# A change to a kernel

A Trainium2 kernel in raw Bass. Each change is traced through the code before it is run; then its result is given, and at the end why.

## The inputs

From the reference program:

~~~python
D_MODEL = 1024
BATCH = 1
SEQ = 2048
DEPTH = 2
DEC_BATCH = 1
DEC_SEQ = 64
PAST_LEN = 1024
CHUNK = 64
Q_BLOCK = 128
EPS = 1e-6
ROPE_BASE = 10000.0
MLA_HEADS = 8
QK_NOPE = 64
QK_ROPE = 32
V_HEAD = 64
Q_LORA = 384
KV_LORA = 256
M_HEADS = 4
M_DK = 64
M_DV = 128
G_HEADS = 8
G_DK = 128
G_DV = 128
CONV_W = 4
MIX_A = MLA_HEADS * V_HEAD + M_HEADS * M_DV
MIX_C = G_HEADS * G_DV
G_CONV_CH = 2 * G_HEADS * G_DK + G_HEADS * G_DV
IN_A_SIZES = (Q_LORA, KV_LORA, QK_ROPE, M_HEADS * M_DK, M_HEADS * M_DK, M_HEADS * M_DV,
              M_HEADS, M_HEADS, M_HEADS * M_DV, MIX_A)
IN_C_SIZES = (G_CONV_CH, G_HEADS, G_HEADS, MIX_C)
IN_A_DIM = sum(IN_A_SIZES)
IN_C_DIM = sum(IN_C_SIZES)
kernel_name = 'hybrid_mla_mlstm_gdn_stream_step'
~~~

## The kernel

This version passes the check below. Parts that the changes do not touch are left out, as marked.

~~~python
from contextlib import ExitStack
import concourse.bass as bass
from concourse import mybir
F32 = mybir.dt.float32
ALU = mybir.AluOpType
ACT = mybir.ActivationFunctionType
AXX = mybir.AxisListType.X
P = 128
D = 1024
SEQ = 2048
DEC = 64
PAST = 1024
KD = D // P
NT = SEQ // P
# ... lines 15 to 21 left out
GH, GD, GC = 8, 128, 3072
# ... lines 23 to 31 left out
class Chain:
    def __init__(self, eng, sem, per_round=0):
        self.eng, self.sem, self.n, self.base, self.k = eng, sem, per_round, 0, 0
    def round(self, t):
        assert self.k in (0, self.n), (self.k, self.n)
        self.base, self.k = t * self.n, 0
    def link(self, ins):
        self.k += 1
        ins.then_inc(self.sem, 1)
        self.eng.wait_ge(self.sem, self.base + self.k)
# ... lines 42 to 53 left out
        self.nc, self.K, self.layer = nc, K, layer
# ... lines 55 to 63 left out
    def load(self, sp, w, b):
        sp.dma_start(self.gate[:, :], b[2 * D:3 * D].partition_broadcast(2)).then_inc(self.bias_in, 16)
        for j in range(3):
            sp.dma_start(self.w[j][:, :, :], w[:, j * D:(j + 1) * D].rearrange("(k p) n -> p k n", p=P)).then_inc(self.w_in[j], 16)
# ... lines 68 to 88 left out
        nc, K, ch, mt = self.nc, self.K, Chain(dve, self.own), self.mt
# ... lines 90 to 104 left out
        ch.link(nc.vector.tensor_tensor(K["scale"][:, self.layer, :, :], mt[:, 8:16, :],
                                        K["cols"][:, g0:g0 + 8].unsqueeze(2).broadcast_to([P, 8, 2]), ALU.mult))
def setup(nc, io, sc, K):
    with ExitStack() as ctx:
        def sb(name, shape):
            return ctx.enter_context(nc.sbuf_tensor(name, shape, F32))
# ... lines 111 to 116 left out
        consts_in, vec_in, bcast_in, cols_done, cols_out, silu_t, silu_done, own, zeroed, zero_set, pad_stored = (
            nc.alloc_semaphore(f"p0_{n}") for n in
            ("consts_in", "vec_in", "bcast_in", "cols_done", "cols_out", "silu_t", "silu_done", "own", "zeroed",
             "zero_set", "pad_stored"))
# ... lines 121 to 185 left out
        for dst, c0 in ((wk, 0), (wv, DN)):
            sp.dma_start(dst[:, k, :].rearrange("p (h d) -> p h d", d=DN),
                         w[k * P:(k + 1) * P, :, c0:c0 + DN]).then_inc(loaded, 16)
def project_a(nc, io, sc, K):
    with ExitStack() as ctx:
        def sb(name, shape):
            return ctx.enter_context(nc.sbuf_tensor("a_" + name, shape, F32))
        def sem(name):
            return nc.alloc_semaphore("a_" + name)
# ... lines 195 to 201 left out
        junk = sb("junk", [P, D])
# ... lines 203 to 210 left out
        qT = sb("qT", [DQ, H, P])
        kT = sb("kT", [DQ, H, P])
# ... lines 213 to 216 left out
        pst = [ctx.enter_context(nc.psum_tensor(f"a_pst{i}", [P, 4, P], F32)) for i in range(2)]
# ... lines 218 to 232 left out
        act_own, dve_own = sem("act_own"), sem("dve_own")
# ... lines 234 to 298 left out
            def claim(name, t):
                b, c = slot(name, t)
                if later(c - 1):
                    pe.wait_ge(freed[b], c - 1)
                return bank[b], filled[b]
# ... lines 304 to 386 left out
            def take(name, t):
                b, c = slot(name, t)
                act.wait_ge(filled[b], c)
                return bank[b], freed[b]
# ... lines 391 to 455 left out
            def take(name, t):
                b, c = slot(name, t)
                dve.wait_ge(filled[b], c)
                return bank[b], freed[b]
# ... lines 460 to 529 left out
def project_past(nc, io, sc, K):
    with ExitStack() as ctx:
        def sb(name, shape):
            return ctx.enter_context(nc.sbuf_tensor("b_" + name, shape, F32))
        def sem(name):
            return nc.alloc_semaphore("b_" + name)
# ... lines 536 to 540 left out
        kT = sb("kT", [DQ, H, PAST])
        v = sb("v", [P, NP, H * DV])
        mod = Modulation(nc, ctx, K, "b_", 1)
        pst, psr, psv, psk = (ctx.enter_context(nc.psum_tensor(f"b_ps{i}", [P, 512], F32)) for i in range(4))
# ... lines 545 to 606 left out
def attend(nc, io, sc, K):
    with ExitStack() as ctx:
        def sb(name, shape):
            return ctx.enter_context(nc.sbuf_tensor("c_" + name, shape, F32))
        def sem(name):
            return nc.alloc_semaphore("c_" + name)
        HALF = 8
        kT = sb("kT", [DQ, H, SEQ + DEC])
# ... lines 615 to 620 left out
        sums = [sb(f"sums{u}", [P, H, 2]) for u in range(2)]
# ... lines 622 to 626 left out
        pst = [ctx.enter_context(nc.psum_tensor(f"c_pst{i}", [P, 4, P], F32)) for i in range(2)]
# ... lines 628 to 634 left out
        scored, expd, part_max, row_max, masked = (
            sem(n) for n in ("scored", "expd", "part_max", "row_max", "masked"))
# ... lines 637 to 644 left out
        tiles = {t: -(-keys[t] // P) for t in order}
# ... lines 646 to 728 left out
            def scores(s):
                t, h = head(s)
                n, k = rows(t), at(t)
                if t == TS:
                    pe.wait_ge(s_keys_in[h], 32)
                elif h == 0 and t % 4 == 0:
                    pe.wait_ge(keys_in[t // 4], 16)
                if h == 0:
                    pe.wait_ge(q_in[k % 2], 16 * (k // 2 + 1))
                for i in range(pieces[t]):
                    if before_at[s, i]:
                        pe.wait_ge(expd, before_at[s, i])
                    c0, c1 = i * HALF * P, min((i + 1) * HALF * P, keys[t])
                    for a in range(c0, c1, 512):
                        b = min(a + 512, c1)
                        o = place[s, i] * HALF * P + a - c0
                        mm = nc.tensor.matmul(ps[:n, o:o + b - a], q[k % 2][:, h, :n],
                                              kT[:, h, col0[t] + a:col0[t] + b], start=True, stop=True)
                    mm.then_inc(scored, 1)
# ... lines 748 to 888 left out
def mlstm(nc, io, sc, K):
    with ExitStack() as ctx:
        def sb(name, shape):
            return ctx.enter_context(nc.sbuf_tensor("m_" + name, shape, F32))
        def sem(name):
            return nc.alloc_semaphore("m_" + name)
        w_out = sb("w_out", [P, KD, D])
        gate = sb("gate", [P, 2, D])
        qk = [sb(f"qk{u}", [P, 512]) for u in range(2)]
# ... lines 898 to 913 left out
        sq = sb("sq", [P, MH, P])
        ex = [sb(f"ex{u}", [P, 16]) for u in range(2)]
        qT = sb("qT", [MK, MH, P])
        kT = sb("kT", [MK, MH, P])
# ... lines 918 to 937 left out
        ident, upto, after, negm, ones = (K["consts"][:, j, :] for j in (0, 1, 2, 4, 6))
# ... lines 939 to 949 left out
        def claim(pe, name, t):
            b, c = at(name, t)
            if later(c - 1):
                pe.wait_ge(freed[b], c - 1)
            return bank[b], filled[b]
        def take(eng, name, t):
            b, c = at(name, t)
            eng.wait_ge(filled[b], c)
            return bank[b], freed[b]
        def used(eng, name, t):
            b, c = at(name, t)
            eng.wait_ge(freed[b], c)
# ... lines 962 to 1139 left out
        def _(act):
# ... lines 1141 to 1144 left out
            def split_heads(dst, o, n, free, scale=1.0):
                nc.scalar.activation(dst[:, 0:MH:2, :n], by_head(o[0:MK, 0:2 * P], n), ACT.Copy, scale=scale)
                nc.scalar.activation(dst[:, 1:MH:2, :n], by_head(o[MK:P, 0:2 * P], n), ACT.Copy,
                                     scale=scale).then_inc(free, 1)
# ... lines 1149 to 1159 left out
            def body(t, u, i, nxt):
# ... lines 1161 to 1166 left out
                for h in range(MH):
                    ins = nc.scalar.activation(e[:n, h, :n], e[:n, h, :n], ACT.Exp, bias=g[u][:n, h:h + 1])
# ... lines 1169 to 1176 left out
        def _(dve):
# ... lines 1178 to 1209 left out
            def residual(t, u, half):
# ... lines 1211 to 1218 left out
                ins = nc.vector.tensor_tensor(xo[:n, c], xo[:n, c], x[u][:n, c], ALU.add)
# ... lines 1220 to 1289 left out
def project_c(nc, io, sc, K):
    with ExitStack() as ctx:
        def sb(name, shape):
            return ctx.enter_context(nc.sbuf_tensor("d_" + name, shape, F32))
        def sem(name):
            return nc.alloc_semaphore("d_" + name)
        NB = GC // P
        W = 4 * P
# ... lines 1298 to 1301 left out
        hT = [sb(f"hT{u}", [P, KD, W]) for u in range(2)]
        past = [sb(f"past{s}", [P, 3, NB]) for s in range(2)]
        prow = sb("prow", [3 * NB, P])
        xb = [sb(f"xb{u}", [P, 3 + W]) for u in range(2)]
# ... lines 1306 to 1312 stand in the diff
        pst = [ctx.enter_context(nc.psum_tensor(f"d_pst{i}", [P, 4, P], F32)) for i in range(2)]
        bank = [ctx.enter_context(nc.psum_tensor(f"d_bank{i}", [P, 512], F32)) for i in range(3)]
        tok = [ctx.enter_context(nc.psum_tensor(f"d_tok{i}", [P, 4, P], F32)) for i in range(2)]
        psc = ctx.enter_context(nc.psum_tensor("d_psc", [P, 512], F32))
        filled = [sem(f"filled{b}") for b in range(3)]
        freed = [sem(f"freed{b}") for b in range(3)]
        turned = [sem(f"turned{b}") for b in range(2)]
        turned_out = [sem(f"turned_out{b}") for b in range(2)]
# ... lines 1321 to 1326 stand in the diff
        tailT, tail_out, tail_stored = sem("tailT"), sem("tail_out"), sem("tail_stored")
        x_in = sem("x_in")
# ... lines 1329 to 1331 left out
        ident, ones = (K["consts"][:, CONST_NAMES.index(n), :] for n in ("ident", "ones"))
        parts = [(c, c + 4 * P) for c in range(0, GC, 4 * P)] + [(GC, W_C)]
        w_sem = [sem(f"w_in{j}") for j in range(len(parts))]
        ROUNDS = [[TS]] + [list(range(r, r + 4)) for r in range(0, NT, 4)]
# ... lines 1336 to 1342 left out
        work, late = [Item("norm", 0), Item("x", 0)], []
        def put_block(r, b):
            turn = Item("turn", r, b)
# ... lines 1346 to 1377 left out
        turns = [w for w in work if w.kind == "turn"]
        xs_items = [w for w in work if w.kind == "x"]
        norms = [w for w in work if w.kind == "norm"]
        zs = [w for w in work if w.kind == "z"]
        banked = [w for w in work if w.kind in ("block", "z", "ab")]
        for group in (blocks, turns, xs_items, norms, zs):
            for k, w in enumerate(group):
                w.k = k
        for k, w in enumerate(banked):
            w.bank, w.held = k % 3, k // 3 + 1
# ... lines 1388 to 1400 stand in the diff
        block = ctx.enter_context(nc.Block())
        @block.sync
        def _(sp):
            sp.dma_start(prow[:, :], io["state_gdn_conv"].rearrange("j (b p) -> (j b) p", p=P)).then_inc(past_in, 16)
            for j, (c0, c1) in enumerate(parts):
                if j >= 2:
                    sp.wait_ge(w_sem[j - 2], 16)
                sp.dma_start(w_in[:, :, c0:c1], io["c_w_in"][:, c0:c1].rearrange("(k p) n -> p k n", p=P)).then_inc(w_sem[j], 16)
# ... lines 1409 to 1419 left out
                    dst = sc["g_qT" if w.a < GH else "g_kT"][t0:t0 + w.tiles, :, w.a % GH, 0:w.n]
# ... lines 1421 to 1432 left out
        def _(pool):
# ... lines 1434 to 1440 left out
            for w in work:
# ... lines 1442 to 1448 left out
                elif w.kind == "block":
# ... lines 1450 to 1455 left out
                    nc.gpsimd.tensor_copy(xb[u][:, 0:3], ends).then_inc(headed, 1)
                    pool.wait_ge(freed[w.bank], w.held)
# ... lines 1458 to 1468 stand in the diff
            pe.wait_ge(past_in, 16)
            nc.tensor.transpose(psc[:, 0:3 * NB], prow[:, :], ident[0:3 * NB, 0:3 * NB]).then_inc(pastT, 1)
            for w in work:
                n = w.n
                if w.kind in ("block", "z", "ab"):
                    if w.r == 0:
                        pe.wait_ge(w_sem[w.a // 4 if w.kind == "block" else -1], 16)
# ... lines 1476 to 1493 left out
                elif w.kind in ("z", "ab"):
                    c0, width = (GC + 16 + w.b * 512, 512) if w.kind == "z" else (GC, 16)
                    for k in range(KD):
                        mm = nc.tensor.matmul(o[:n, 0:width], hT[w.r % 2][:, k, w.a * P:w.a * P + n],
                                              w_in[:, k, c0:c0 + width], start=(k == 0), stop=(k == KD - 1))
                    mm.then_inc(filled[w.bank], 1)
                elif w.kind == "turn":
                    if w.a >= GH:
                        u = w.v % 2
                        pe.wait_ge(silu_done, w.k + 1)
                        if w.v >= 2:
                            pe.wait_ge(turned_out[u], w.v // 2)
# ... lines 1506 to 1512 stand in the diff
                        else:
                            pe.wait_ge(past_set, 1)
                        if tails:
# ... lines 1516 to 1526 stand in the diff
                    if w.r > 0:
                        pe.wait_ge(tail_out, 1)
                    nc.tensor.transpose(psc[0:3 * NB, 0:P], past[SAMPLE if w.r == 0 else PROMPT][:, :, :].rearrange("p j b -> p (j b)"),
# ... lines 1530 to 1535 stand in the diff
                if w.kind == "norm":
# ... lines 1537 to 1539 left out
                    nc.scalar.activation(xn[:n, :], x[:n, :], ACT.Square, scale=float(D) ** -0.5,
                                         accum_out=xs[:n, 0:1]).then_inc(x_squared, 1)
                    act.wait_ge(x_squared, w.k + 1)
                elif w.kind == "x":
                    s = SAMPLE if w.r == 0 else PROMPT
                    for k in range(KD):
                        if k % 4 == 0:
                            act.wait_ge(xT_done, 2 * w.k + 1 + k // 4)
                        ins = nc.scalar.activation(hT[w.r % 2][:, k, w.a * P:w.a * P + n], pst[k // 4][:, k % 4, :n],
                                                   ACT.Identity, bias=K["shift"][:, 1, k, s:s + 1],
                                                   scale=K["scale"][:, 1, k, s:s + 1])
                        if k % 4 == 3:
                            ins.then_inc(hT_done, 1)
                elif w.kind == "block":
# ... lines 1554 to 1558 left out
                    nc.scalar.activation(xb[u][:, 3:3 + w.w], bank[w.bank][:, 0:w.w], ACT.Copy).then_inc(freed[w.bank], 1)
                    act.wait_ge(convolved, w.k + 1)
                    if w.k >= 1:
                        act.wait_ge(silu_done, w.k)
                    nc.scalar.activation(th[:, 0:w.w], cv[:, 0:w.w], ACT.Tanh).then_inc(tanhed, 1)
                elif w.kind == "z":
# ... lines 1565 to 1568 left out
                    nc.scalar.activation(tz[:n, :], bank[w.bank][:n, :], ACT.Tanh, scale=0.5).then_inc(z_tanh, 1)
# ... lines 1570 to 1575 stand in the diff
                elif w.kind == "tails":
# ... lines 1577 to 1580 left out
                    nc.scalar.activation(prow[:, :], psc[0:3 * NB, 0:P], ACT.Copy).then_inc(tail_out, 1)
# ... lines 1582 to 1586 left out
        def _(dve):
# ... lines 1588 to 1592 left out
            for w in work:
# ... lines 1594 to 1601 left out
                elif w.kind == "block":
# ... lines 1603 to 1609 left out
                    for j in range(1, CW):
                        ins = nc.vector.scalar_tensor_tensor(cv[:, 0:w.w], xb[u][:, j:j + w.w], tap[j],
                                                             cv[:, 0:w.w], ALU.mult, ALU.add)
                        if j < CW - 1:
                            ch.link(ins)
                    ins.then_inc(convolved, 1)
                    dve.wait_ge(tanhed, w.k + 1)
                    if w.k >= 2:
# ... lines 1618 to 1629 stand in the diff
                                          psc[:n, c0:c0 + 8 * m].rearrange("p (j e) -> p j e", e=8)[:, :, 0]).then_inc(sums_out, 1)
                elif w.kind == "z":
# ... lines 1632 to 1636 left out
                elif w.kind == "ab":
# ... lines 1638 to 1640 left out
def local(nc, io, sc, K):
    with ExitStack() as ctx:
        def sb(name, shape):
            return ctx.enter_context(nc.sbuf_tensor("l_" + name, shape, F32))
        def sem(name):
            return nc.alloc_semaphore("l_" + name)
        GR = range(2)
        LAG = 9
        NB = 4
# ... lines 1650 to 1664 stand in the diff
        prod = sb("prod", [P, 2048])
# ... lines 1666 to 1670 left out
        u16 = sb("u16", [P, NT + 1, 2 * GH])
# ... lines 1672 to 1692 stand in the diff
            a = i + LAG
            work += [("X32", i), ("E", a), ("TT32", i), ("KK0", a), ("X64", i), ("KK1", a), ("TT64", i), ("qk", a)]
# ... lines 1695 to 1701 stand in the diff
        def claim(pe, name, i):
            k = use[name, i]
            if k >= 8:
                pe.wait_ge(freed[k % 8], k // 8)
            return bank[k % 8], filled[k % 8]
        def done(eng, name, i):
            k = use[name, i]
            eng.wait_ge(filled[k % 8], k // 8 + 1)
        def take(eng, name, i):
            done(eng, name, i)
            return bank[use[name, i] % 8], freed[use[name, i] % 8]
        def used(eng, name, i):
            k = use[name, i]
            eng.wait_ge(freed[k % 8], k // 8 + 1)
        def heads(c):
            return slice(4 * c, 4 * c + 4)
        def view(o, m=P):
            return o[:, :].rearrange("p (h m) -> p h m", m=m)
# ... lines 1720 to 1722 left out
        block = ctx.enter_context(nc.Block())
# ... lines 1724 to 1741 stand in the diff
                b, j = IN_BATCH[i]
                if j == 0 and b >= 2:
                    sp.wait_ge(T_ready, b - 1)
                sp.wait_ge(st_D[i % 2], 64 * (i // 2 + 1))
                sp.dma_start(B[b % 2][j * 32:(j + 1) * 32, 0:SQ * SQ], sc["g_D"][TL[i]]).then_inc(B_in[b % 2], 16)
            def store_batch(b):
                n, m0 = 32 * len(BATCH[b]), 32 * BATCH[b][0]
                sp.wait_ge(T_ready, b + 1)
                sp.dma_start(sc["g_T"][m0:m0 + n, :], T[b % 2][:n, 0:SQ * SQ]).then_inc(st_T, 16)
                sp.wait_ge(TT_ready, b + 1)
                sp.dma_start(sc["g_TTd"][m0:m0 + n, :], TT[:n, :]).then_inc(st_TT, 16)
# ... lines 1753 to 1774 left out
            def next_levels(i):
# ... lines 1776 to 1779 left out
                        load_levels(x)
# ... lines 1781 to 1788 stand in the diff
                if a == 5:
# ... lines 1790 to 1796 stand in the diff
                    gather(a - 1)
                next_levels(i)
# ... lines 1799 to 1806 stand in the diff
                sp.wait_ge(st_D[u], 64 * n)
            for v in range(RING):
                sp.wait_ge(st_out[v], 32 * len(range(v, TILES, RING)))
        @block.tensor
        def _(pe):
            def products(name, i, left, right):
                o, fill = claim(pe, name, i)
                c = int(name[-1])
# ... lines 1815 to 1829 stand in the diff
                pe.wait_ge(lv_in[v], LV * (i // RING + 1))
                used(pe, "KK1", i)
# ... lines 1832 to 1835 left out
                mm.then_inc(fill, 1)
            def level32_out(i):
                v, x = i % RING, Xe[i % 2]
                o, fill = claim(pe, "TT32", i)
# ... lines 1840 to 1845 left out
                o, fill = claim(pe, "T10", i)
# ... lines 1847 to 1850 left out
            def level64(i):
                v = i % RING
                o, fill = claim(pe, "X64", i)
# ... lines 1854 to 1857 left out
                mm.then_inc(fill, 1)
            def level64_out(i):
                v = i % RING
                o, fill = claim(pe, "TT64", i)
                used(pe, "X64", i)
                used(pe, "TT32", i)
                for h in range(GH):
                    mm = nc.tensor.matmul(o[0:64, h * 64:(h + 1) * 64], X64[i % 2][64:128, h, :], TTo[v][64:128, h, 64:128],
                                          start=True, stop=True)
# ... lines 1867 to 1884 stand in the diff
                    level32_out(i)
                elif name == "X64":
# ... lines 1887 to 1890 left out
        def _(act):
            nc.scalar.activation(ea[:, :], K["a_log"], ACT.Exp).then_inc(par_a, 1)
            act.wait_ge(par_d, 1)
            nc.scalar.activation(soft[:, :, :], soft[:, :, :], ACT.Exp, scale=-1.0).then_inc(par_a, 1)
            act.wait_ge(par_a, 2)
            nc.scalar.activation(soft[:, :, :], soft[:, :, :], ACT.Ln, bias=1.0).then_inc(par_a, 1)
            nc.scalar.activation(lr[:, :, :], lr[:, :, :], ACT.Ln).then_inc(par_a, 1)
# ... lines 1898 to 1915 stand in the diff
                    done(act, "T10", i - 2)
                for r, q in PAIRS:
                    ins = nc.scalar.activation(Xe[i % 2][quarter(q), :, :], o[quarter(q), 0:GH * SQ].rearrange(
                        "p (h m) -> p h m", m=SQ), ACT.Copy)
                ins.then_inc(free, 1)
            def level32_out(i):
                o, free = take(act, "T10", i)
                nc.scalar.activation(Tc[i % RING][quarter(1), :, 0:SQ], o[quarter(1), 0:GH * SQ].rearrange(
                    "p (h m) -> p h m", m=SQ), ACT.Copy).then_inc(free, 1)
            def level64(i):
# ... lines 1926 to 1928 left out
                nc.scalar.activation(X64[i % 2][64:128, :, :], view(o, 64)[64:128], ACT.Copy).then_inc(free, 1)
# ... lines 1930 to 1941 stand in the diff
                if b >= 1:
                    act.wait_ge(st_TT, 16 * b)
                nc.scalar.activation(TT[:n, :].rearrange("p (s i) -> p s i", i=SQ),
                                     T[b % 2][:n, 0:SQ * SQ].rearrange("p (i s) -> p s i", s=SQ), ACT.Copy).then_inc(TT_ready, 1)
            for name, i in work:
                if name == "E":
# ... lines 1948 to 1955 stand in the diff
                    level32(i)
                elif name == "TT32":
                    level32_out(i)
                elif name == "X64":
                    level64(i)
                elif name == "TT64":
                    level64_out(i)
                    if i == 12:
# ... lines 1964 to 2005 stand in the diff
            NTH = [P, NT + 1, GH]
            ch.link(nc.vector.tensor_tensor(u16[:, :, 0:GH], K["abb"][:, :, 0:GH], K["dt_b"].unsqueeze(1).broadcast_to(NTH), ALU.add))
            ch.link(nc.vector.tensor_scalar(u16[:, :, GH:], K["abb"][:, :, GH:], -1.0, None, ALU.mult))
            ch.link(nc.vector.tensor_scalar(lr[:, :, :], K["ss"][:, :, GH:], EPS, None, ALU.add))
            nc.vector.scalar_tensor_tensor(soft[:, :, :], u16[:, :, :], -1.0, u16[:, :, :], ALU.mult, ALU.max).then_inc(par_d, 1)
            ch.link(nc.vector.tensor_scalar(K["eq"][:, :, :], K["ss"][:, :, 0:GH], EPS, EPS * GD, ALU.add, ALU.mult))
            dve.wait_ge(par_a, 4)
            ch.link(nc.vector.scalar_tensor_tensor(soft[:, :, :], u16[:, :, :], 0.0, soft[:, :, :], ALU.max, ALU.add))
            nc.vector.scalar_tensor_tensor(lb[:, :, :], soft[:, :, GH:], -1.0, lr[:, :, :], ALU.mult, ALU.subtract).then_inc(par_d, 1)
            ch.link(nc.vector.tensor_tensor(gg[:, :, :], soft[:, :, 0:GH], ea[:, :].unsqueeze(1).broadcast_to(NTH), ALU.mult))
# ... lines 2016 to 2021 stand in the diff
            inv = Chain(dve, inv_own)
# ... lines 2023 to 2034 stand in the diff
                for i in range(1, 8):
                    w = prod[:n, 0:4 * i * i].rearrange("p (q c j) -> p q c j", c=i, j=i)
                    inv.link(nc.vector.tensor_tensor(
                        w, Tq[:, :, 0:i, 0:i].rearrange("p q j c -> p q c j"),
                        Bq[:, :, 0:i, i].unsqueeze(2).broadcast_to([n, 4, i, i]), ALU.mult))
                    inv.link(nc.vector.tensor_reduce(Tq[:, :, i, 0:i], w, AXX, ALU.add))
            def at_block(a, n, r0, c0, rows_, cols_):
                return a[:n, 0:SQ * SQ].rearrange("p (s i) -> p s i", i=SQ)[:, r0:r0 + rows_, c0:c0 + cols_]
            def contract(n, out, left, right, i, c, j, last=None):
# ... lines 2044 to 2047 left out
                ins = nc.vector.tensor_reduce(out, w, AXX, ALU.add)
# ... lines 2049 to 2058 left out
            def blocks32(b, n, step):
# ... lines 2060 to 2064 left out
                else:
                    contract(n, at_block(T[b % 2], n, 16, 0, 8, 16), at_block(T[b % 2], n, 16, 16, 8, 8), x[:, 0:8, :], 8, 16, 8)
                    contract(n, at_block(T[b % 2], n, 24, 0, 8, 16), at_block(T[b % 2], n, 24, 16, 8, 16), x, 8, 16, 16, T_ready)
            def invert(b, step):
                n = 32 * len(BATCH[b])
                if step == 0:
                    dve.wait_ge(B_in[b % 2], 16 * sum(len(BATCH[x]) for x in range(b % 2, b + 1, 2)))
                    if b >= 2:
                        dve.wait_ge(st_T, 16 * (b - 1))
                        dve.wait_ge(TT_ready, b - 1)
                    blocks8(b, n)
                elif step == 1:
# ... lines 2077 to 2079 left out
            def level32_out(i):
                o, free = take(dve, "TT32", i)
                for r, q in PAIRS:
                    ins = nc.vector.tensor_copy(TTo[i % RING][quarter(r), :, quarter(q)],
                                                o[quarter(r), 0:GH * SQ].rearrange("p (h m) -> p h m", m=SQ))
                ins.then_inc(free, 1)
            def solve(a):
                b, step = (a - 1) // 4, (a - 1) % 4
                if 0 <= b < len(BATCH):
                    invert(b, step)
# ... lines 2090 to 2097 stand in the diff
                solve(a)
            for i in range(13, TILES):
                level32_out(i)
def recur(nc, io, sc, K):
    with ExitStack() as ctx:
        def sb(name, shape):
            return ctx.enter_context(nc.sbuf_tensor("r_" + name, shape, F32))
        def sem(name):
            return nc.alloc_semaphore("r_" + name)
        GR = range(2)
        TILES = NT + 1
# ... lines 2109 to 2111 left out
        kT, qT, TT, aT, z, ke, vb = ([sb(f"{n}{u}", [P, GH, P]) for u in range(2)]
# ... lines 2113 to 2126 left out
        kT_in, qT_in, TT_in, aT_in, kv_in, z_in, x_in = (
            [sem(f"{n}_in{u}") for u in range(2)] for n in ("kT", "qT", "TT", "aT", "kv", "z", "x"))
# ... lines 2129 to 2134 left out
        sx, nk = K["sx"], K["nk"]
# ... lines 2136 to 2148 left out
        def claim(pe, name, t):
            b = BANK[name]
            if count[name, t] > 1:
                pe.wait_ge(freed[b], count[name, t] - 1)
            return bank[b], filled[b]
        def take(eng, name, t):
            done(eng, name, t)
            return bank[BANK[name]], freed[BANK[name]]
        def done(eng, name, t):
            eng.wait_ge(filled[BANK[name]], count[name, t])
        def used(eng, name, t):
            eng.wait_ge(freed[BANK[name]], count[name, t])
        def heads(c):
            return slice(4 * c, 4 * c + 4)
        def view(o):
            return o[:, :].rearrange("p (h m) -> p h m", m=P)
# ... lines 2165 to 2177 left out
        def _(sp):
# ... lines 2179 to 2239 left out
        def _(pe):
            def products(name, t, c, left, right):
                o, filled_ = claim(pe, f"{name}{c}", t)
                for h in range(4 * c, 4 * c + 4):
                    mm = nc.tensor.matmul(o[:, (h - 4 * c) * P:(h - 4 * c + 1) * P], left(h), right(h), start=True, stop=True)
                mm.then_inc(filled_, 1)
# ... lines 2246 to 2293 left out
        def _(act):
# ... lines 2295 to 2297 left out
            def square_x(t):
# ... lines 2299 to 2302 left out
                nc.scalar.activation(yo[:n, :], x[t % 2][:n, :], ACT.Square, scale=float(D) ** -0.5,
                                     accum_out=fs[:n, 0:1]).then_inc(x2_squared, 1)
            for t in range(TILES):
# ... lines 2306 to 2317 left out
                for h in range(GH):
                    sq = nc.scalar.activation(mix[:, h, :], o_sb[:, h, :], ACT.Square, accum_out=ms[:, h:h + 1])
# ... lines 2320 to 2455 left out
        sc = {"ym": scratch("ym", (T, S_W)), "v": scratch("v", (T, H * DV)), "kT": scratch("kT", (DQ, H, T)),
              "qT": scratch("qT", (DQ, H, T)), "pv": scratch("pv", (PAST, H * DV)),
              "pkT": scratch("pkT", (DQ, H, PAST)), "x1": scratch("x1", (T, D)),
              "mix": scratch("mix", (T, D)), "qkv": scratch("qkv", (SEQ + P, GC)), "z": scratch("z", (T, D)), "gate": scratch("gate", (2, 2, D)),
              "g_T": scratch("g_T", ((NT + 1) * 32, 1024)), "g_TTd": scratch("g_TTd", ((NT + 1) * 32, 1024))}
# ... lines 2461 to 2463 left out
        K = {}
# ... lines 2465 to 2512 left out
    for name, shape in OUTPUTS:
# ... lines 2514 to 2517 left out
~~~

## The check

Each version is built for the chip and then run in the instruction-level simulator with its race detector on. The run must end, and the outputs must be finite and agree with the reference within bounds. A version can fail by a data race, a semaphore race, a deadlock, NaN or inf, wrong values, a read of memory that it has not written, or a refusal by the build. The simulator fills memory that was never written with NaN and refuses most reads of bytes that still belong to an earlier tile. The race detector takes semaphore waits and drains, with what follows from them, as order. Queue order serves between TensorE's matmuls and transposes, except in the row-tile case below; on another engine it does not order a compute instruction's write after an earlier compute instruction's read, whatever the distance. It also counts as data races, when nothing orders them, two engines on one PSUM bank and 32-partition quadrant, reads included; two matmuls from different row tiles of one tiling mode into one bank and quadrant; and two Pool instructions in which different Q7 cores both read or both write the same 16 partitions, the cores being counted from each operand's start partition. A wait on an engine's compute instruction covers its earlier compute instructions. Most reads of SBUF or PSUM bytes last written under another tensor's name are refused, padding included.

## Change 1, to the kernel above

~~~diff
--- before.py
+++ after.py
@@ -1306,7 +1306,8 @@
         cv = sb("cv", [P, W])
         th = sb("th", [P, W])
         sl = [sb(f"sl{u}", [P, W]) for u in range(2)]
-        sq = sb("sq", [P, W])
+        sq = [sb(f"sq{u}", [P, W]) for u in range(2)]
+        junk = sb("junk", [P, P])
         ts = [sb(f"ts{u}", [P, 4, P]) for u in range(2)]
         tz = sb("tz", [P, 512])
         zo = sb("zo", [P, 512])
@@ -1321,6 +1322,7 @@
         (past_in, pastT, past_set, past_zero, wconv_half, x_squared, x_mean, x_rstd, x_scaled, xT_done, hT_done) = (
             sem(n) for n in ("past_in", "pastT", "past_set", "past_zero", "wconv_half", "x_squared", "x_mean", "x_rstd",
                              "x_scaled", "xT_done", "hT_done"))
+        act_own = sem("act_own")
         (headed, tailed, convolved, tanhed, silu_done, squared, summed, sums_out, z_tanh, own) = (
             sem(n) for n in ("headed", "tailed", "convolved", "tanhed", "silu_done", "squared", "summed", "sums_out",
                              "z_tanh", "own"))
@@ -1388,13 +1390,12 @@
         for w in blocks:
             w.turn = next(x for x in turns if x.block is w)
         wide = [w for w in turns if w.a < 2 * GH]
+        queries = [w for w in turns if w.a < GH]
         tokens = [w for w in turns if w.a >= GH]
-        for group, name in ((wide, "q"), (tokens, "v")):
-            for k, w in enumerate(group):
-                if name == "q":
-                    w.q = k
-                else:
-                    w.v = k
+        for k, w in enumerate(queries):
+            w.q = k
+        for k, w in enumerate(tokens):
+            w.v = k
         for w in wide:
             w.stored = sum(1 for y in wide if y.k % 2 == w.k % 2 and y.k <= w.k)
         rounds_x = {r: sum(len(ROUNDS[y]) for y in range(r + 1)) for r in range(len(ROUNDS))}
@@ -1458,11 +1459,6 @@
                     pool.wait_ge(headed, w.k + 1)
                     nc.gpsimd.tensor_copy(ends, xb[u][:, w.w:w.w + 3]).then_inc(tailed, 1)
                     pool.wait_ge(tailed, w.k + 1)
-                elif w.kind == "turn" and w.a < 2 * GH:
-                    pool.wait_ge(silu_done, w.k + 1)
-                    if w.q >= 1:
-                        pool.wait_ge(summed, w.q)
-                    nc.gpsimd.tensor_tensor(sq[:, 0:w.w], sl[w.k % 2][:, 0:w.w], sl[w.k % 2][:, 0:w.w], ALU.mult).then_inc(squared, 1)
         @block.tensor
         def _(pe):
             tails = 0
@@ -1506,7 +1502,7 @@
                         for j in range(w.tiles):
                             mm = nc.tensor.transpose(tok[u][:n, j, :], sl[w.k % 2][:, j * n:(j + 1) * n], ident)
                         mm.then_inc(turned[u], 1)
-                    if w.a < 2 * GH:
+                    if w.a < GH:
                         pe.wait_ge(squared, w.q + 1)
                         if w.q >= 1:
                             pe.wait_ge(sums_out, w.q)
@@ -1516,11 +1512,11 @@
                             pe.wait_ge(tail_out, tails)
                         c0 = 256 + w.q % 2 * 32
                         for j in range(w.tiles):
-                            mm = nc.tensor.matmul(psc[:n, c0 + 8 * j:c0 + 8 * j + 8], sq[:, j * n:(j + 1) * n], ones[:, 0:8],
+                            mm = nc.tensor.matmul(psc[:n, c0 + 8 * j:c0 + 8 * j + 8], sq[w.q % 2][:, j * n:(j + 1) * n], ones[:, 0:8],
                                                   start=True, stop=True)
                         mm.then_inc(summed, 1)
                 elif w.kind == "tails":
-                    summed_up = sum(1 for y in wide if work.index(y) < work.index(w))
+                    summed_up = sum(1 for y in queries if work.index(y) < work.index(w))
                     tails += 1
                     pe.wait_ge(sums_out, summed_up)
                     pe.wait_ge(tailed, 1 + max(b.k for b in blocks if (b.r == 0) == (w.r == 0)))
@@ -1530,6 +1526,7 @@
                                         ident).then_inc(tailT, 1)
         @block.scalar
         def _(act):
+            ch = Chain(act, act_own)
             tails = 0
             for w in work:
                 n = w.n
@@ -1570,6 +1567,10 @@
                 elif w.kind == "turn" and w.a >= GH:
                     u = w.v % 2
                     act.wait_ge(turned[u], w.v // 2 + 1)
+                    if w.a < 2 * GH:
+                        for j in range(w.tiles):
+                            t = ROUNDS[w.r][j]
+                            ch.link(nc.scalar.activation(junk[:n, :], tok[u][:n, j, :], ACT.Square, accum_out=K["ss"][:n, t, w.a:w.a + 1]))
                     if w.v >= 2:
                         act.wait_ge(st_t[u], 16 * (w.v // 2))
                     nc.scalar.activation(ts[u][:n, 0:w.tiles, :], tok[u][:n, 0:w.tiles, :], ACT.Copy).then_inc(turned_out[u], 1)
@@ -1618,12 +1619,19 @@
                         last = turns[w.k - 2]
                         if last.a >= GH:
                             dve.wait_ge(turned[last.v % 2], last.v // 2 + 1)
+                        if last.a < GH:
+                            dve.wait_ge(squared, last.q + 1)
                         if last.a < 2 * GH:
-                            dve.wait_ge(squared, last.q + 1)
                             dve.wait_ge(st_s[u], 16 * last.stored)
                     nc.vector.scalar_tensor_tensor(sl[u][:, 0:w.w], th[:, 0:w.w], 1.0, cv[:, 0:w.w],
                                                    ALU.add, ALU.mult).then_inc(silu_done, 1)
-                elif w.kind == "turn" and w.a < 2 * GH:
+                    if w.a < GH:
+                        q = w.turn.q
+                        dve.wait_ge(silu_done, w.k + 1)
+                        if q >= 2:
+                            dve.wait_ge(summed, q - 1)
+                        nc.vector.tensor_tensor(sq[q % 2][:, 0:w.w], sl[u][:, 0:w.w], sl[u][:, 0:w.w], ALU.mult).then_inc(squared, 1)
+                elif w.kind == "turn" and w.a < GH:
                     t0, m, c0 = ROUNDS[w.r][0], w.tiles, 256 + w.q % 2 * 32
                     dve.wait_ge(summed, w.q + 1)
                     nc.vector.tensor_copy(K["ss"][:n, t0:t0 + m, w.a],
@@ -1650,15 +1658,15 @@
         TILES = NT + 1
         RING = 4
         DEEP = LAG + 2
+        LOADS = 3
         TL = [TS] + list(range(NT))
         BATCH = [[0]] + [list(range(b, b + 4)) for b in range(1, TILES, 4)]
         IN_BATCH = {i: (b, j) for b, batch in enumerate(BATCH) for j, i in enumerate(batch)}
         SQ = 32
         FLAT = SQ * SQ + SQ
-        kT, qT, gm, M, aT = ([sb(f"{n}{u}", [P, GH, P]) for u in range(2)] for n in ("kT", "qT", "gm", "M", "aT"))
+        kT, qT = ([sb(f"{n}{v}", [P, GH, P]) for v in range(LOADS)] for n in ("kT", "qT"))
+        M, aT = ([sb(f"{n}{u}", [P, GH, P]) for u in range(2)] for n in ("M", "aT"))
         nA = [sb(f"nA{v}", [P, GH, P]) for v in range(DEEP)]
-        mu = sb("mu", [P, GH, P])
-        qs = sb("qs", [P, GH, P])
         B = [sb(f"B{u}", [P, FLAT]) for u in range(2)]
         T = [sb(f"T{u}", [P, FLAT]) for u in range(2)]
         TT = sb("TT", [P, SQ * SQ])
@@ -1672,21 +1680,22 @@
         soft = sb("soft", [P, NT + 1, 2 * GH])
         lr = sb("lr", [P, NT + 1, GH])
         lb = sb("lb", [P, NT + 1, GH])
+        nb = sb("nb", [P, NT + 1, GH])
         ea = sb("ea", [P, GH])
         bank = [ctx.enter_context(nc.psum_tensor(f"l_bank{i}", [P, 512], F32)) for i in range(8)]
         filled = [sem(f"filled{b}") for b in range(8)]
         freed = [sem(f"freed{b}") for b in range(8)]
         par_d, par_a, own, inv_own, cleared = (sem(n) for n in ("par_d", "par_a", "own", "inv_own", "cleared"))
-        kT_in, qT_in, st_aT, st_D, B_in = ([sem(f"{n}{u}") for u in range(2)] for n in ("kT_in", "qT_in", "st_aT", "st_D", "B_in"))
-        gm_ready, mu_ready, aT_ready, T_ready, TT_ready, st_T, st_TT = (
-            sem(n) for n in ("gm_ready", "mu_ready", "aT_ready", "T_ready", "TT_ready", "st_T", "st_TT"))
+        kT_in, qT_in = ([sem(f"{n}_in{v}") for v in range(LOADS)] for n in ("kT", "qT"))
+        st_aT, st_D, B_in = ([sem(f"{n}{u}") for u in range(2)] for n in ("st_aT", "st_D", "B_in"))
+        masked, T_ready, TT_ready, st_T, st_TT = (sem(n) for n in ("masked", "T_ready", "TT_ready", "st_T", "st_TT"))
         lv_in = [sem(f"lv_in{v}") for v in range(RING)]
         st_out = [sem(f"st_out{v}") for v in range(RING)]
         LV = 16 * 7
         const = {name: K["consts"][:, j, :] for j, name in enumerate(CONST_NAMES)}
         ident = const["ident"]
         gg, sx = K["gg"], K["sx"]
-        work = []
+        work = [("sums", 0)]
         for a in range(LAG):
             work += [("E", a), ("KK0", a), ("KK1", a), ("qk", a)]
         for i in range(TILES - LAG):
@@ -1695,7 +1704,7 @@
         tail = list(range(TILES - LAG, TILES))
         for g in (tail[0:1], tail[1:3], tail[3:5], tail[5:7], tail[7:9]):
             work += [(n, i) for n in ("X32", "TT32", "X64", "TT64") for i in g]
-        BANKS = {"E": ("E0", "E1", "small"), "KK0": ("KK0",), "KK1": ("KK1",),
+        BANKS = {"sums": ("sums",), "E": ("E0", "E1"), "KK0": ("KK0",), "KK1": ("KK1",),
                  "qk": ("qk0", "qk1"), "X32": ("X32",), "TT32": ("TT32", "T10"), "X64": ("X64",), "TT64": ("TT64",)}
         order = [(name, i) for w, i in work for name in BANKS[w]]
         use = {key: k for k, key in enumerate(order)}
@@ -1724,18 +1733,18 @@
         @block.sync
         def _(sp):
             def load(i):
-                u, t = i % 2, TL[i]
-                if i >= 2:
-                    done(sp, "qk1", i - 2)
-                sp.dma_start(kT[u][:, :, :], sc["g_kT"][t]).then_inc(kT_in[u], 16)
-                sp.dma_start(qT[u][:, :, :], sc["g_qT"][t]).then_inc(qT_in[u], 16)
+                v, t = i % LOADS, TL[i]
+                if i >= LOADS:
+                    done(sp, "qk1", i - LOADS)
+                sp.dma_start(kT[v][:, :, :], sc["g_kT"][t]).then_inc(kT_in[v], 16)
+                sp.dma_start(qT[v][:, :, :], sc["g_qT"][t]).then_inc(qT_in[v], 16)
             def store_products(i):
                 u, t = i % 2, TL[i]
                 used(sp, "KK1", i)
                 for r in range(NB):
                     sp.dma_start(sc["g_D"][t][r * GH:(r + 1) * GH, :].rearrange("h (s i) -> s h i", i=SQ),
                                  nA[i % DEEP][quarter(r), :, quarter(r)]).then_inc(st_D[u], 16)
-                sp.wait_ge(aT_ready, 2 * i + 2)
+                used(sp, "qk1", i)
                 sp.dma_start(sc["g_aT"][t][0:64], aT[u][0:64, :, :]).then_inc(st_aT[u], 16)
                 sp.dma_start(sc["g_aT"][t][64:128, :, 64:128], aT[u][64:128, :, 64:128]).then_inc(st_aT[u], 16)
             def gather(i):
@@ -1781,8 +1790,8 @@
                 elif j == 0:
                     for x in BATCH[b][2:4]:
                         load_levels(x)
-            load(0)
-            load(1)
+            for i in range(LOADS):
+                load(i)
             for a in range(LAG):
                 if a >= 1:
                     gather(a - 1)
@@ -1790,7 +1799,7 @@
                     store_batch(0)
                     load_levels(0)
                 store_products(a)
-                load(a + 2)
+                load(a + LOADS)
             for i in range(TILES):
                 a = i + LAG
                 if a - 1 < TILES:
@@ -1799,8 +1808,8 @@
                 store_levels(i)
                 if a < TILES:
                     store_products(a)
-                if a + 2 < TILES:
-                    load(a + 2)
+                if a + LOADS < TILES:
+                    load(a + LOADS)
             for u in range(2):
                 n = (TILES + 1 - u) // 2
                 sp.wait_ge(st_aT[u], 32 * n)
@@ -1815,15 +1824,20 @@
                 for h in range(4):
                     mm = nc.tensor.matmul(o[:, h * P:(h + 1) * P], left[:, 4 * c + h, :], right[:, 4 * c + h, :], start=True, stop=True)
                 mm.then_inc(fill, 1)
+            def sums():
+                o, fill = claim(pe, "sums", 0)
+                n = (NT + 1) * GH
+                for j, name in enumerate(("upto", "after", "ones")):
+                    mm = nc.tensor.matmul(o[:, j * n:(j + 1) * n], const[name], gg[:, :, :].rearrange("p t h -> p (t h)"),
+                                          start=True, stop=True)
+                mm.then_inc(fill, 1)
             def decays(i):
                 for c in GR:
                     o, fill = claim(pe, f"E{c}", i)
-                    pe.wait_ge(gm_ready, 2 * i + c + 1)
-                    nc.tensor.matmul(view(o), const["after"], gm[i % 2][:, heads(c), :], start=True, stop=True).then_inc(fill, 1)
-                o, fill = claim(pe, "small", i)
-                for j, name in enumerate(("upto", "after", "ones")):
-                    mm = nc.tensor.matmul(o[:, j * GH:(j + 1) * GH], const[name], gg[:, TL[i], :], start=True, stop=True)
-                mm.then_inc(fill, 1)
+                    for h in range(4):
+                        g = gg[:, TL[i], 4 * c + h:4 * c + h + 1]
+                        mm = nc.tensor.matmul(o[:, h * P:(h + 1) * P], g.broadcast_to([P, P]), const["upto"], start=True, stop=True)
+                    mm.then_inc(fill, 1)
             def level32(i):
                 v = i % RING
                 o, fill = claim(pe, "X32", i)
@@ -1867,18 +1881,20 @@
                 mm.then_inc(fill, 1)
             pe.wait_ge(par_d, 3)
             for name, i in work:
-                u = i % 2
-                if name == "E":
+                v = i % LOADS
+                if name == "sums":
+                    sums()
+                elif name == "E":
                     decays(i)
                 elif name == "KK0":
-                    pe.wait_ge(kT_in[u], 16 * (i // 2 + 1))
-                    products("KK0", i, kT[u], kT[u])
+                    pe.wait_ge(kT_in[v], 16 * (i // LOADS + 1))
+                    products("KK0", i, kT[v], kT[v])
                 elif name == "KK1":
-                    products("KK1", i, kT[u], kT[u])
+                    products("KK1", i, kT[v], kT[v])
                 elif name == "qk":
-                    pe.wait_ge(qT_in[u], 16 * (i // 2 + 1))
-                    products("qk0", i, kT[u], qT[u])
-                    products("qk1", i, kT[u], qT[u])
+                    pe.wait_ge(qT_in[v], 16 * (i // LOADS + 1))
+                    products("qk0", i, kT[v], qT[v])
+                    products("qk1", i, kT[v], qT[v])
                 elif name == "X32":
                     level32(i)
                 elif name == "TT32":
@@ -1898,18 +1914,21 @@
             act.wait_ge(par_d, 2)
             nc.scalar.activation(K["nk"][:, :, :], lr[:, :, :], ACT.Exp, scale=0.5).then_inc(par_a, 1)
             nc.scalar.activation(K["bk"][:, :, :], lb[:, :, :], ACT.Exp).then_inc(par_a, 1)
+            act.wait_ge(par_d, 4)
+            n = (NT + 1) * GH
+            o, free = take(act, "sums", 0)
+            nc.scalar.activation(sx[:, :, :, :].rearrange("p t j h -> p j t h"),
+                                 o[:, 0:3 * n].rearrange("p (j t h) -> p j t h", j=3, h=GH), ACT.Exp).then_inc(free, 1)
             def decays(i):
                 for c in GR:
                     o, free = take(act, f"E{c}", i)
                     if i >= 2:
                         used(act, f"KK{c}", i - 2)
-                        act.wait_ge(mu_ready, 2 * (i - 2) + c + 1)
+                        used(act, f"qk{c}", i - 2)
                     for h in range(4):
                         ins = nc.scalar.activation(M[i % 2][:, 4 * c + h, :], o[:, h * P:(h + 1) * P], ACT.Exp,
-                                                   bias=lb[:, TL[i], 4 * c + h:4 * c + h + 1])
+                                                   bias=nb[:, TL[i], 4 * c + h:4 * c + h + 1])
                     ins.then_inc(free, 1)
-                o, free = take(act, "small", i)
-                nc.scalar.activation(sx[:, TL[i], :, :], o[:, 0:3 * GH].rearrange("p (j h) -> p j h", h=GH), ACT.Exp).then_inc(free, 1)
             def level32(i):
                 o, free = take(act, "X32", i)
                 if i >= 2:
@@ -1930,12 +1949,6 @@
             def level64_out(i):
                 o, free = take(act, "TT64", i)
                 nc.scalar.activation(TTo[i % RING][0:64, :, 64:128], view(o, 64)[0:64], ACT.Copy).then_inc(free, 1)
-            def scores(i):
-                for c in GR:
-                    o, free = take(act, f"qk{c}", i)
-                    if i >= 1:
-                        act.wait_ge(aT_ready, 2 * (i - 1) + c + 1)
-                    nc.scalar.activation(qs[:, heads(c), :], view(o), ACT.Copy).then_inc(free, 1)
             def turned_batch(b):
                 n = 32 * len(BATCH[b])
                 act.wait_ge(T_ready, b + 1)
@@ -1948,8 +1961,6 @@
                     decays(i)
                     if i == 5:
                         turned_batch(0)
-                elif name == "qk":
-                    scores(i)
                 elif name == "X32":
                     if i in (0, 4, 8):
                         turned_batch(i // 4 + 1)
@@ -1964,42 +1975,16 @@
                         turned_batch(4)
         @block.gpsimd
         def _(pool):
-            def over_rows(a, m=P):
-                return a.unsqueeze(2).broadcast_to([a.shape[0], a.shape[1], m])
-            def over_heads(name, m=4):
-                return const[name].unsqueeze(1).broadcast_to([P, m, P])
-            def sources(i):
-                for c in GR:
-                    if i >= 2:
-                        done(pool, f"E{c}", i - 2)
-                    nc.gpsimd.tensor_tensor(gm[i % 2][:, heads(c), :], over_rows(gg[:, TL[i], heads(c)]), over_heads("upto"),
-                                            ALU.mult).then_inc(gm_ready, 1)
             def masks(i):
                 for c in GR:
                     used(pool, f"E{c}", i)
-                    if i >= 1:
-                        pool.wait_ge(aT_ready, 2 * (i - 1) + c + 1)
-                    nc.gpsimd.tensor_tensor(mu[:, heads(c), :], M[i % 2][:, heads(c), :], over_heads("upto"),
-                                            ALU.mult).then_inc(mu_ready, 1)
-            def scores(i):
-                u = i % 2
-                for c in GR:
-                    used(pool, f"qk{c}", i)
-                    pool.wait_ge(mu_ready, 2 * i + c + 1)
-                    if c == 0 and i >= 2:
-                        pool.wait_ge(st_aT[u], 32 * (i // 2))
-                    nc.gpsimd.tensor_tensor(aT[u][:, heads(c), :], qs[:, heads(c), :], mu[:, heads(c), :],
-                                            ALU.mult).then_inc(aT_ready, 1)
+                    m = M[i % 2][:, heads(c), :]
+                    nc.gpsimd.affine_select(m, m, [[0, 4], [1, P]], ALU.is_ge, 0.0, base=0, channel_multiplier=-1).then_inc(masked, 1)
             for v in range(RING):
                 nc.gpsimd.memset(TTo[v][:, :, :], 0.0).then_inc(cleared, 1)
                 nc.gpsimd.memset(Tc[v][:, :, :], 0.0).then_inc(cleared, 1)
-            pool.wait_ge(par_d, 3)
-            sources(0)
             for a in range(TILES):
-                if a + 1 < TILES:
-                    sources(a + 1)
                 masks(a)
-                scores(a)
         @block.vector
         def _(dve):
             ch = Chain(dve, own)
@@ -2016,6 +2001,9 @@
             ch.link(nc.vector.tensor_scalar(gg[:, :, :], gg[:, :, :], -1.0, None, ALU.mult))
             nc.vector.memset(gg[DEC:P, TS, :], 0.0).then_inc(par_d, 1)
             dve.wait_ge(par_d, 3)
+            o, _ = take(dve, "sums", 0)
+            nc.vector.tensor_tensor(nb[:, :, :], lb[:, :, :], o[:, 0:(NT + 1) * GH].rearrange("p (t h) -> p t h", h=GH),
+                                    ALU.subtract).then_inc(par_d, 1)
             for u in range(2):
                 ch.link(nc.vector.memset(T[u][:, :], 0.0))
                 ch.link(nc.vector.memset(T[u][:, 0:SQ * SQ + SQ].rearrange("p (s i) -> p s i", i=SQ + 1)[:, :, 0:1], 1.0))
@@ -2023,12 +2011,19 @@
             def decayed(i):
                 for c in GR:
                     o, free = take(dve, f"KK{c}", i)
-                    used(dve, f"E{c}", i)
+                    dve.wait_ge(masked, 2 * i + c + 1)
                     if c == 0 and i >= DEEP:
                         done(dve, "X64", i - DEEP)
                         dve.wait_ge(st_D[(i - DEEP) % 2], 64 * ((i - DEEP) // 2 + 1))
                     nc.vector.scalar_tensor_tensor(nA[i % DEEP][:, heads(c), :], view(o), -1.0, M[i % 2][:, heads(c), :],
                                                    ALU.mult, ALU.mult).then_inc(free, 1)
+            def attended(i):
+                u = i % 2
+                for c in GR:
+                    o, free = take(dve, f"qk{c}", i)
+                    if c == 0 and i >= 2:
+                        dve.wait_ge(st_aT[u], 32 * (i // 2))
+                    nc.vector.tensor_tensor(aT[u][:, heads(c), :], view(o), M[u][:, heads(c), :], ALU.mult).then_inc(free, 1)
             def blocks8(b, n):
                 Bq = B[b % 2][:n, :].rearrange("p (q r) -> p q r", r=264)[:, :, 0:256].rearrange("p q (j c) -> p q j c", c=SQ)
                 Tq = T[b % 2][:n, :].rearrange("p (q r) -> p q r", r=264)[:, :, 0:256].rearrange("p q (j c) -> p q j c", c=SQ)
@@ -2090,8 +2085,9 @@
             for a in range(TILES):
                 if a >= LAG:
                     level32_out(a - LAG)
+                decayed(a)
+                attended(a)
                 solve(a)
-                decayed(a)
             for a, levels in ((17, (8, 9, 10)), (18, (11, 12)), (19, ()), (20, ())):
                 for i in levels:
                     level32_out(i)
~~~

### Trace

1. Hunks in order.
- project_c: `sq` becomes two buffers. `junk` and `act_own` are new. `q` counts only queries (a < GH). Pool's squaring is removed. PE's sums matmul runs for queries only. ACT squares `tok[u]` for keys into `K["ss"]`. DVE squares queries inside the block item.
- local buffers: kT/qT become three deep; gm, mu and qs go; `nb` is new. `masked` replaces gm_ready, mu_ready and aT_ready.
- local work: one "sums" bank use, E made from a broadcast `gg` column, M exponentiated with bias `nb`, Pool `affine_select` in place, DVE `attended` from PSUM. DVE order changes from `solve(a); decayed(a)` to `decayed(a); attended(a); solve(a)`.

2. project_c, `sq`. DVE waits `silu_done, w.k + 1`, then for q >= 2 `summed, q - 1`, then writes sq[q%2]. For q=2 that is summed >= 1, so PE has read sq[0]. PE waits `squared, w.q + 1`. At q=0 it takes the `past_set` branch, and later `sums_out, w.q` keeps PE off `psc` while DVE reads it. Reuse of sl[u] after a query waits on squared and the store; after a key, on `turned` and the store. Both readers are covered.

3. Key sums. ACT waits `turned[u]`, squares each j into `junk`, and `ch.link` orders the rewrites. The Copy that increments turned_out follows, so PE's wait on it covers the squares. Operands: PSUM read, SBUF output, [n,1] accumulator in a column that DVE no longer writes. Tails wait on sums_out counted over `queries`, which matches the new count. Keys no longer touch psc, so their lost tail_out wait is not needed.

4. Space. project_c grows by 2048 + 512 bytes per partition. local drops 16 KiB and gains 8 KiB plus 544 bytes. The other tensors are partly left out, so no total can be formed.

5. Sums bank. n = 17*8 = 136 and 3*136 = 408 fp32, inside one bank. `par_d` reaches 3 with the memset, and nb makes it 4. DVE reads bank 0 for nb; ACT reads it only after `par_d, 4`, so the two reads do not collide. freed[0] becomes 1 by ACT; E1(1), k=8, claims after that.

6. Values. A stationary operand with g in every column gives E[m,n] = sum over k of g[k]*upto[k,n] = cum[n]. With the bias lb[m] - cum[m], this equals the former cum[n] - cum[m] + lb[m] for n >= m. For n < m the exponent is now positive; could it overflow? The select pattern n - p >= 0 replaces those entries with 0.0 rather than multiplying, so an inf would not become NaN in nA or aT. The sizes of a_log and dt are not printed, so this stays a minor risk.

7. M's life. ACT writes M, Pool waits `used E{c}`, and DVE waits `masked, 2*i+c+1` before decayed(i); attended(i) follows. ACT rewrites M at i+2 after `used KK{c}` and `used qk{c}` of i. For i=2 that is KK0(0) and qk0(0), both DVE reads of M[0]. Pool's in-place access keeps each Q7 core on its own partitions. This chain is complete.

8. Loads. load(3) waits `done qk1, 0`, filled by PE after every read of kT[0] and qT[0]. PE's counts 16*(i//3+1) match one DMA per semaphore. Last: a=13 loads 16. aT: attended(2) waits st_aT[0] >= 32, and the store waits `used qk1`.

9. Bank cycle. Early E0(a) has k = 1+6a. X32(0) is k=55, claiming after qk0(7). In a steady round X64 claims after the previous qk0, and KK1 after the previous qk1. DVE frees both in the previous round. attended(a) needs SP's store a-2. No printed wait points back to a later DVE instruction, so a deadlock does not show.

10. The moved `solve(a)`: which waits did the old order provide? solve(4) is batch 0, step 3. Its final `contract(..., 8, 16, 16, T_ready)` ends in a `tensor_reduce(out, w, ...)` given T_ready as its `last` semaphore. solve(5) is batch 1, step 0, and blocks8's first instruction writes `prod[:n, 0:4]`. The reduce before it reads scratch of 8*16*16 = 2048 elements, which is the size of `prod`. A DVE write after an earlier DVE instruction's read of the same bytes needs a wait or an explicit drain.

11. Old order: solve(4), decayed(4). `used KK1(4)` released the D store, then gather(4), then B_in[1]. invert(1,0) waits B_in[1] >= 64, and a wait on decayed(4) covers the earlier reduce. New order: decayed(4), attended(4), solve(4). gather(4) now follows only KK1(4) and qk1(4), both before solve(4). SP runs gather(4) ahead of store_batch(0), so T_ready does not enter either.

12. Does another wait between them reach back to that reduce?
- KK0(5), k=33, claims after k=25, E0(4), freed by ACT. KK1(5) claims after E1(4).
- qk0(5), k=35, claims after KK0(4), and qk1(5) after KK1(4). Both come before solve(4).
- masked for 5 comes from ACT E(5), which waits on KK and qk of 3. PE's E0(5) claims after qk0(3).
- st_aT[1] >= 64 covers tiles 1 and 3.
- ACT's `turned_batch(0)`, which waits T_ready, comes after decays(5).
- `if b >= 2` skips the TT_ready and st_T waits at b=1.
None covers it.

13. Is the last reduce waited on at once inside `contract`? The lines after its `ins =` are left out. Passing T_ready as `last` fits an increment in place of `inv.link`, as ordinary contracts have none. The later `inv.link` waits come after the first write to prod. At b=2 the gap closes differently: level32_out(0) waits TT32(0), which needs ACT's X32(0), issued after turned_batch(1) waited T_ready >= 2. Batch 1 alone is exposed.

14. Weighing. The riskiest access is the first prod write of blocks8 for batch 1, against batch 0's final reduce read. It lost its only visible order when solve moved behind decayed and attended. A detector that ignores DVE queue order would report it on every schedule, unless an unseen line waits after the last contract. Overflow of M and SBUF space are lesser risks. A data race is the forecast.

Verdict before the run: it fails with a data race (chance of passing: 32 in 100).

### Result

The version produced NaN or inf.

~~~text
NonfiniteError: dt.float32@l_bank0_set+128:[[512, 128], [1, 128]]_acted has 27 nonfinite elements, 0.164794921875%
~~~

## Trying a fix

Step 6 found the overflow but judged it harmless. The message's 27 of 16384 elements are Exp output read from l_bank0 at +128, which fits bank use 8: E1(1), h=1, head 5. Selecting after Exp is too late; a repair has to mask the exponent, in PSUM.

~~~diff
--- before.py
+++ after.py
@@ -1682,4 +1682,5 @@
         lb = sb("lb", [P, NT + 1, GH])
         nb = sb("nb", [P, NT + 1, GH])
+        far = sb("far", [P, P])
         ea = sb("ea", [P, GH])
         bank = [ctx.enter_context(nc.psum_tensor(f"l_bank{i}", [P, 512], F32)) for i in range(8)]
@@ -1837,5 +1838,6 @@
                     for h in range(4):
                         g = gg[:, TL[i], 4 * c + h:4 * c + h + 1]
-                        mm = nc.tensor.matmul(o[:, h * P:(h + 1) * P], g.broadcast_to([P, P]), const["upto"], start=True, stop=True)
+                        nc.tensor.matmul(o[:, h * P:(h + 1) * P], g.broadcast_to([P, P]), const["upto"], start=True, stop=False)
+                        mm = nc.tensor.matmul(o[:, h * P:(h + 1) * P], ident, far[:, :], start=False, stop=True)
                     mm.then_inc(fill, 1)
             def level32(i):
@@ -2000,4 +2002,5 @@
             ch.link(nc.vector.tensor_tensor(gg[:, :, :], soft[:, :, 0:GH], ea[:, :].unsqueeze(1).broadcast_to(NTH), ALU.mult))
             ch.link(nc.vector.tensor_scalar(gg[:, :, :], gg[:, :, :], -1.0, None, ALU.mult))
+            nc.vector.tensor_scalar(far[:, :], const["after"], -1e6, None, ALU.mult)
             nc.vector.memset(gg[DEC:P, TS, :], 0.0).then_inc(par_d, 1)
             dve.wait_ge(par_d, 3)
~~~

The constant after is 1 exactly where n < m, so the second matmul lowers those exponents by a million and Exp gives 0; the others gain 0. PE's wait for par_d 3 covers the write of far. Each head's pair closes before the next start. The tile costs 512 bytes per partition. The main risk is the race on prod of steps 10 to 14, which the early stop may have hidden. Chance of passing: 42 in 100.

The patched version failed with a data race.

~~~text
RaceCondition: Single-core race (core 0)
WRITE(l_prod) without proper synchronization with prior op READ(l_prod) which is DVE instruction #2571, but this WRITE is only synchronized with DVE instructions through #2570.
Prior Instruction I-20922 : DVE TensorReduce wait:S[l_inv_own]>=29 out=[dt.float32@l_T0_set+768:[[1056, 32], [32, 8], [1, 16]]] in=[dt.float32@l_prod_set:[[2048, 32], [16, 128], [1, 16]]] op=AluOpType.add axis=AxisListType.X  update:S[l_T_ready]++1
Current Instruction I-20935 : DVE TensorTensor wait:S[l_B_in1]>=64 out=[dt.float32@l_prod_set:[[2048, 128], [1, 4]]] in=[dt.float32@l_T1_set:[[1056, 128], [264, 4]], dt.float32@l_B1_set+1:[[1056, 128], [264, 4]]] op=AluOpType.mult  update:S[l_inv_own]++1
~~~

### A second try, on top of the first

The run shows the first fault gone: no nonfinite value is reported, and a race that the stop had hidden now shows. Prior instruction I-20922 is batch 0's last TensorReduce; it reads l_prod, writes l_T0 and increments l_T_ready. I-20935, with l_B_in1 >= 64, is the first prod write of blocks8 for batch 1. Only DVE instructions through #2570 are covered, while the read is #2571. The move of `solve(a)` behind `decayed(a)` and `attended(a)` set it off: B_in[1] now rests on KK1(4) and qk1(4), which precede solve(4). The write needs a wait or an explicit drain that covers the reduce; a wait on the reduce's own increment will serve. Step 0 of `invert` is the place, since it serves every batch; T_ready is then b, and the moved order stays.

~~~diff
--- before.py
+++ after.py
@@ -2068,4 +2068,6 @@
                 if step == 0:
                     dve.wait_ge(B_in[b % 2], 16 * sum(len(BATCH[x]) for x in range(b % 2, b + 1, 2)))
+                    if b >= 1:
+                        dve.wait_ge(T_ready, b)
                     if b >= 2:
                         dve.wait_ge(st_T, 16 * (b - 1))
~~~

T_ready reaches b when the last reduce of batch b - 1 completes, and that reduce comes earlier in DVE's own queue, so the wait orders its read of prod before the new write and cannot deadlock. No buffer or count changes. What remains is a later fault that the race hid, such as a value out of bounds or another reuse in the tail rounds; both seem less likely than a pass. Chance of passing: 83 in 100.

The patched version passed the check.

The run confirms both repairs together (not on a chip); the first try had already removed the nonfinite values. The last patch cures the `prod` race with a wait the write needs. "has to mask the exponent, in PSUM" is too narrow: an SBUF copy bounded before Exp, or the former `gm` product with the bias `lb`, would serve. With `far`, `affine_select` becomes redundant. The first try rests on left-out lines in one point: the lines that fill the constants are not printed, and that `after` is 1 exactly where n < m is inferred from its former use.

## Why change 1 failed

The check lists NaN or inf among the failures and applies this to an intermediate result as well. The former kernel contracted `after` with `gm` (g times `upto`), which sums g over m < k <= n. For n < m that sum is empty, so the exponent there was just lb. On a chip the outcome is unclear (not run): a fill of 0.0 would discard the inf if the select never does arithmetic on it.

The second rule is the detector's: on DVE a write after an earlier instruction's read of the same bytes needs a wait or an explicit drain. Before, `decayed(4)` stood behind that reduce and released the gather.

The trace in hindsight. Step 6 reached the exact place, "for n < m the exponent is now positive; could it overflow?", then set it aside because the inf would be replaced and not become NaN in nA or aT. It tested the wrong condition: inf on the way already fails. It also compared old and new exponents only for n >= m, and so never noted that the old matmul gave zero in the other half. The printed `const["after"]` with `over_heads("upto")`, the sign of gg and the length of the sum showed a bounded exponent made unbounded. The difference cum[n] - cum[m] spans up to 127 steps, and fp32 Exp overflows once that difference plus lb[m] passes about 88.7. Step 14 then called overflow lesser.

Steps 10 to 13 found the second fault, the `prod` reuse, which the first stop hid and the next run reported.

To carry over. When a masked difference of cumulative decays is moved so that the mask comes after Exp, bound the exponent in the half that will be discarded as well; under this check an inf there fails even if a later select drops it. When a call moves within a queue, find which waits its old place supplied, scratch reuse included.
